# A change to a kernel

A Trainium2 kernel in Tile. Each change is traced through the code before it is run; then its result is given, and at the end why.

## The inputs

From the reference program:

~~~python
D_MODEL = 1024
BATCH = 1
SEQ = 256
DEPTH = 2
CHUNK = 64
Q_BLOCK = 128
D_FF = 2816
NORM_EPS = 1e-6
A_HEADS = 4
A_QK_DIM = 64
A_V_DIM = 2 * A_QK_DIM
A_WIDTH = A_HEADS * A_V_DIM
A_COLS = 3 * A_WIDTH
B_HEAD_DIM = 64
B_WIDTH = D_MODEL - A_WIDTH
B_HEADS = B_WIDTH // B_HEAD_DIM
B_DECAY_RANK = 64
B_A_RANK = 64
B_GATE_RANK = 128
B_VRES_RANK = 32
B_LN_EPS = 64e-5
B_COLS = 3 * B_WIDTH + B_DECAY_RANK + B_A_RANK + B_GATE_RANK
B_SPLITS = [B_WIDTH, 2 * B_WIDTH, 3 * B_WIDTH, 3 * B_WIDTH + B_DECAY_RANK,
            3 * B_WIDTH + B_DECAY_RANK + B_A_RANK]
EVEN_IN = A_COLS + B_COLS
C_HEADS = 4
C_QK_DIM = D_MODEL // C_HEADS
C_V_DIM = 2 * C_QK_DIM
C_QK_WIDTH = C_HEADS * C_QK_DIM
C_V_WIDTH = C_HEADS * C_V_DIM
ODD_IN = 2 * C_QK_WIDTH + 2 * C_V_WIDTH
N_EVEN = (DEPTH + 1) // 2
N_ODD = DEPTH // 2
kernel_name = 'hybrid_diffattn_rwkv7_retention_macaron'
~~~

The reference program's inputs, by name, type and shape:

~~~text
x: float32 [1, 256, 1024]
norms: float32 [2, 6, 1024]
ffn_wgu: float32 [2, 2, 1024, 5632]
ffn_wd: float32 [2, 2, 2816, 1024]
even_w_in: float32 [1, 1024, 3328]
even_w_out: float32 [1, 1024, 1024]
diff_lam: float32 [1, 4, 64]
diff_subln: float32 [1, 128]
rwkv_mu: float32 [1, 1792]
rwkv_vec: float32 [1, 7, 512]
rwkv_w_up: float32 [1, 64, 512]
rwkv_a_up: float32 [1, 64, 512]
rwkv_g_up: float32 [1, 128, 512]
rwkv_v0: float32 [0, 512]
rwkv_v_down: float32 [0, 512, 32]
rwkv_v_up: float32 [0, 32, 512]
odd_w_in: float32 [1, 1024, 6144]
odd_w_out: float32 [1, 2048, 1024]
~~~

## The kernel

This version passes the check below. Parts that the changes do not touch are left out, as marked.

~~~python
import math
from contextlib import ExitStack
import numpy as np
import concourse.bass as bass
import concourse.tile as tile
from concourse import mybir
F32 = mybir.dt.float32
F32R = mybir.dt.float32r
BF16 = mybir.dt.bfloat16
AF = mybir.ActivationFunctionType
ALU = mybir.AluOpType
AX = mybir.AxisListType
PSUM = bass.MemoryType.PSUM
P = 128
D = 1024
SEQ = 256
NFF = 2816
NCH = NFF // 256
EPS = 1e-6
LN_EPS = 64e-5
KW = 0.5 * math.exp(-0.5)
LAM_INIT = 0.2
NW = 8
NRAW = 3
LAG = 3
U_FFN, U_EVEN, U_ODD = 3 * NCH, 17, 32
PLAN = [("ffn", 0, 0), ("even", 0, 0), ("ffn", 0, 1), ("ffn", 1, 0), ("odd", 1, 0), ("ffn", 1, 1)]
SIZES = {"ffn": U_FFN, "even": U_EVEN, "odd": U_ODD}
def _columns(spec):
    at, n = {}, 0
    for name, w in spec:
        at[name] = (n, n + w)
        n += w
    return at, n
C0, C0_N = _columns([("ident", 128)])
CE, CE_N = _columns(
    [("sl", 64), ("mk", 256), ("m1", 64), ("eye", 64)]
    + [(f"m{b}", 64) for b in (2, 4, 8, 16, 32)]
    + [("smi", 128), ("last", 128), ("ucum", 129), ("dist", 256), ("ind", 2)]
)
CO, CO_N = _columns([("dec", 4 * 2 * 128)])
PR, PR_N = _columns(
    [("gpre", 6 * 8), ("mu_k", 4), ("mu_r", 4), ("mu_s", 3), ("k_k", 4), ("k_a", 4), ("r_k", 8)]
# ... lines 44 to 52 left out
    def put(name, v):
        a, b = CE[name]
        ce[:, a:b] = v
    put("sl", c64 < r)
    put("mk", np.concatenate([c128 > p, c128 >= p], axis=1))
    def level(b):
        return (r // (2 * b) == c64 // (2 * b)) & (r % (2 * b) >= b) & (c64 % (2 * b) < b)
# ... lines 60 to 79 left out
def _layout(inputs):
    a = {n: np.asarray(v) for n, v in inputs.items()}
    f = np.float32
    def cols(w, k_tiles=4):
        k, n = w.shape
        return w.reshape(-1, k_tiles, P, n).transpose(0, 2, 1, 3).reshape(-1, P, k_tiles * n)
    def ffn(l, j):
        gu = a["ffn_wgu"][l, j].reshape(2, 4, P, 2, NCH, 256).transpose(4, 0, 2, 1, 3, 5).reshape(NCH, 2, P, 2048)
        dn = cols(a["ffn_wd"][l, j], 2)
        out = []
        for c in range(NCH):
            out += [gu[c, 0], gu[c, 1]]
            if c:
                out.append(dn[c - 1])
        return out + [dn[NCH - 1]]
    def even():
        w, out = a["even_w_in"][0], []
        b0 = 1536
        for c in (b0 + 512, b0, None, b0 + 1024, 512, 1024, 0):
            out += list(cols(w[:, b0 + 1536 :], 8) if c is None else cols(w[:, c : c + 512]))
        return out + list(cols(a["even_w_out"][0], 2))
    def odd():
        w, out = a["odd_w_in"][0], []
        wo = list(cols(a["odd_w_out"][0], 2))
        def ch(c):
            return list(cols(w[:, c : c + 512]))
        for c in range(2):
            out += ch(c * 512) + ch(1024 + c * 512)
        for h in range(4):
            out += ch(2048 + h * 512) + ch(4096 + h * 512)
            if h:
                out += wo[2 * h - 2 : 2 * h]
        return out + wo[6:8]
    units = []
    for kind, l, j in PLAN:
        units += ffn(l, j) if kind == "ffn" else even() if kind == "even" else odd()
    wts = np.ascontiguousarray(np.stack(units))
    par = np.zeros((P, PR_N), f)
    def put(name, v):
        s, e = PR[name]
        par[: v.shape[0], s:e] = v
# ... lines 121 to 125 left out
    s, _ = PR["mu_s"]
# ... lines 127 to 132 left out
    s, _ = PR["r_k"]
# ... lines 134 to 156 left out
R_GPOST, R_MUV, R_LNW, R_LNB, R_SUB, R_LAM = 0, 6144, 6656, 7168, 7680, 7808
class Trunk:
    def __init__(self, ctx, tc, io, out, plan):
        self.tc, self.nc, self.io, self.out, self.plan = tc, tc.nc, io, out, plan
        nc = self.nc
        pool = lambda *a, **k: ctx.enter_context(tc.tile_pool(*a, **k))
        self.sb = pool(name="sb", bufs=1)
        self.raw_p = pool(name="raw", bufs=NRAW)
        self.w_p = pool(name="wsp", bufs=NW)
        self.ps_p = pool(name="ps", bufs=2, space=PSUM)
        self.mix = None
        self.ident = self.sb.tile([P, P], F32, name="ident")
        self.par = self.sb.tile([P, PR_N], F32, name="par")
        self.mhalf = self.sb.tile([P, 4], F32, name="mhalf")
        self.x = []
        for b in range(2):
            t = self.sb.tile([P, D], F32, name=f"x{b}")
# ... lines 174 to 180 left out
        self.n_units = sum(SIZES[s[0]] for s in plan)
        self.pos = [0, 0]
        self.raws, self.split, self.n_dma, self.n_split = {}, {}, 0, 0
    def col(self, name, i=0, rows=P):
        s = PR[name][0] + i
        return self.par[:rows, s : s + 1]
    def t2(self, name, n=512):
        t = self.sb.tile([P, 516], F32, tag="t2", name=name, bufs=5)
        return t if n > 512 else t[:, :n]
    def small(self, n, name, bufs=4):
        return self.sb.tile([P, n], F32, tag=name, name=name, bufs=bufs)
    def ps(self, tag, name="ps"):
        return self.ps_p.tile([P, 512], F32, tag=tag, name=name)
    def tp(self, name="tp"):
        return self.ps("tp", name)
    def row(self, tile_ap, start, n):
        self.nc.gpsimd.dma_start(out=tile_ap, in_=self.io["rows"][start : start + n].partition_broadcast(P))
    def pump(self):
        nc = self.nc
        lim = min(2 * self.n_units, 2 * min(self.pos) + NW)
        while self.n_split < lim:
            while self.n_dma < min(2 * self.n_units, self.n_split + NRAW):
                i = self.n_dma
                r = self.raw_p.tile([P, 1024], F32, tag="raw", name="raw")
# ... lines 205 to 207 left out
            i = self.n_split
            r = self.raws.pop(i)
            h = self.w_p.tile([P, 1024], F32R, tag="wh", name="wh")
            l = self.w_p.tile([P, 1024], F32R, tag="wl", name="wl")
            nc.scalar.copy(out=h, in_=r)
            nc.vector.tensor_tensor(out=l, in0=r, in1=h.bitcast(F32), op=ALU.subtract)
            self.split.setdefault(i // 2, []).append((h, l))
            self.n_split += 1
    def proj(self, ps, u, first, last, xT, width=512):
        w = self.split[u]
        xh, xl = xT
        n = 2048 // width
        k0 = 0 if first else 8 - n
        mm = self.nc.tensor.matmul
        for i in range(n):
            h, l = w[2 * i // n]
            c = slice(i % (n // 2) * width, (i % (n // 2) + 1) * width)
            kt = k0 + i
            mm(ps[:, :width], lhsT=xh[:, kt, :], rhs=h[:, c], start=first and i == 0, stop=False)
            mm(ps[:, :width], lhsT=xh[:, kt, :], rhs=l[:, c], start=False, stop=False)
            mm(ps[:, :width], lhsT=xl[:, kt, :], rhs=h[:, c], start=False, stop=last and i == n - 1)
    def outp(self, acc, u, hT, first, last):
        w = self.split[u]
        hh, hl = hT
        mm = self.nc.tensor.matmul
        for n in range(2):
            for t in range(2):
                wh, wl = w[t]
                c = slice(n * 512, n * 512 + 512)
                tt = slice(t * P, t * P + P)
                mm(acc[n], lhsT=hh[:, tt], rhs=wh[:, c], start=first and t == 0, stop=False)
                mm(acc[n], lhsT=hh[:, tt], rhs=wl[:, c], start=False, stop=False)
                mm(acc[n], lhsT=hl[:, tt], rhs=wh[:, c], start=False, stop=last and t == 1)
    def turn(self, b, src):
        nc = self.nc
        tp = self.tp()
        for t in range(2):
            nc.tensor.transpose(tp[:, t * P : (t + 1) * P], src[:, t * P : (t + 1) * P], self.ident)
        hh = self.sb.tile([P, 256], F32R, tag=f"hh{b}", name="hh", bufs=2)
        hl = self.sb.tile([P, 256], F32R, tag=f"hl{b}", name="hl", bufs=2)
        nc.scalar.copy(out=hh, in_=tp[:, :256])
        nc.vector.tensor_tensor(out=hl, in0=tp[:, :256], in1=hh.bitcast(F32), op=ALU.subtract)
        return hh, hl
    def power(self, v, eps, n=1, name="rs"):
        s = self.small(n, "pw_in")
        r = self.small(n, name, bufs=6)
        self.nc.vector.tensor_scalar(out=s, in0=v, scalar1=eps, scalar2=None, op0=ALU.add)
        self.nc.gpsimd.tensor_tensor(out=r, in0=s, in1=self.mhalf[:, :n], op=ALU.pow)
        return r
    def power2(self, v, eps, name):
        s = self.small(1, "ssv")
        r = self.small(1, name)
        self.nc.vector.scalar_tensor_tensor(
            out=s, in0=v[:, 0:1], scalar=eps, in1=v[:, 1:2], op0=ALU.add, op1=ALU.add
        )
        self.nc.gpsimd.tensor_tensor(out=r, in0=s, in1=self.mhalf[:, :1], op=ALU.pow)
        return r
    def sumsq(self, v, scale, out):
        junk = self.sb.tile([P, 512], BF16, tag="junk", name="junk")
        self.nc.scalar.activation(out=junk[:, : v.shape[1]], in_=v, func=AF.Square, scale=scale, accum_out=out)
    def pre(self, b, gi):
        nc, x = self.nc, self.x[b]
        xh = self.sb.tile([P, 8, P], F32R, tag=f"xh{b}", name="xh")
        xl = self.sb.tile([P, 8, P], F32R, tag=f"xl{b}", name="xl")
        for q in range(2):
            tp = self.tp()
            for i in range(4):
                kt = q * 4 + i
                nc.tensor.transpose(tp[:, i * P : (i + 1) * P], x[:, kt * P : (kt + 1) * P], self.ident)
            for i in range(4):
                kt = q * 4 + i
                g = self.col("gpre", gi * 8 + kt)
                t = tp[:, i * P : (i + 1) * P]
                nc.scalar.mul(out=xh[:, kt, :], in_=t, mul=g)
                nc.vector.scalar_tensor_tensor(
                    out=xl[:, kt, :], in0=t, scalar=g, in1=xh[:, kt, :].bitcast(F32), op0=ALU.mult, op1=ALU.subtract
                )
        ss = self.small(2, "ss2")
        for q in range(2):
            self.sumsq(x[:, q * 512 : q * 512 + 512], 1.0 / 32, ss[:, q : q + 1])
        return (xh, xl), self.power2(ss, EPS, f"rs{b}")
    def gpost(self, i):
        if i not in self.gp:
            t = self.sb.tile([P, D], F32, tag="gpost", name="gpost")
            self.row(t, R_GPOST + i * D, D)
            self.gp = {i: t}
        return self.gp[i]
    def post(self, b, acc, gi, half):
        nc, x = self.nc, self.x[b]
        s = 2.0 if half else 1.0
        gp = self.gpost(gi)
        ss = self.small(2, "ss2")
        yg = []
        for q in range(2):
            self.sumsq(acc[q], s / 32, ss[:, q : q + 1])
            y = self.t2("yg")
            nc.vector.tensor_tensor(out=y, in0=acc[q], in1=gp[:, q * 512 : q * 512 + 512], op=ALU.mult)
            yg.append(y)
        rs = self.power2(ss, EPS * s * s, "rsp")
        for q in range(2):
            c = slice(q * 512, q * 512 + 512)
            nc.vector.scalar_tensor_tensor(
                out=x[:, c], in0=yg[q], scalar=rs[:, 0:1], in1=x[:, c], op0=ALU.mult, op1=ALU.add
            )
    def ffn(self, b, u, l, j):
        nc = self.nc
        gi = l * 3 + 2 * j
        xT, rs = self.pre(b, gi)
        self.gpost(gi)
        acc = None
        hs, hT = {}, {}
        for c in range(NCH):
            ps = self.ps("mm")
            self.proj(ps, u, True, False, xT)
            u += 1
            yield
            if c:
                hT[c - 1] = self.turn(b, hs.pop(c - 1))
            self.proj(ps, u, False, True, xT)
            u += 1
            t = self.t2("sgh")
            sg, h = t[:, :256], t[:, 256:]
            nc.scalar.activation(out=sg, in_=ps[:, :256], func=AF.Silu, scale=rs[:, 0:1])
            nc.vector.scalar_tensor_tensor(
                out=h, in0=ps[:, 256:], scalar=rs[:, 0:1], in1=sg, op0=ALU.mult, op1=ALU.mult
            )
            hs[c] = h
            yield
            if c:
                if acc is None:
                    acc = [self.ps(f"ac{b}") for _ in range(2)]
                self.outp(acc, u, hT.pop(c - 1), c == 1, False)
                u += 1
                yield
        self.outp(acc, u, self.turn(b, hs.pop(NCH - 1)), False, True)
        self.post(b, acc, gi, True)
        yield
    def odd(self, b, u, l, j):
        nc, mx = self.nc, self.mix
        gi = l * 3 + 1
        xT, rs = self.pre(b, gi)
        self.gpost(gi)
        if "dec" not in self.shared:
            t = mx.tile([P, 4, 2, P], F32, name="dec")
# ... lines 352 to 354 left out
        sT = mx.tile([P, 4, 1 + b, P], F32, name=f"sT{b}")
        def chunk():
            nonlocal u
            ps = self.ps("mm")
            self.proj(ps, u, True, False, xT)
            u += 1
            yield ps
            self.proj(ps, u, False, True, xT)
            u += 1
            yield ps
        def turned(ps, name, bufs=1):
            z = self.t2("z")
            nc.scalar.mul(out=z, in_=ps, mul=rs[:, 0:1])
            tp = self.tp()
            for i in range(4):
                nc.tensor.transpose(tp[:, i * P : (i + 1) * P], z[:, i * P : (i + 1) * P], self.ident)
            t = mx.tile([P, 4, P], F32, tag=name, name=name, bufs=bufs)
            nc.vector.tensor_copy(out=t.rearrange("p a b -> p (a b)"), in_=tp)
            return t
        for c in range(2):
            for ps in chunk():
                yield
            qT = turned(ps, f"qT{b}")
            for ps in chunk():
                yield
            kT = turned(ps, f"kT{b}", 2)
            self.shared[f"kT{b}{c}"] = kT
            keys = [self.shared[f"kT{kb}{c}"] for kb in range(b + 1)]
            sp = self.tp("sp")
            for h in range(2):
                for kb in range(b + 1):
                    o = (h * (b + 1) + kb) * P
                    for i in range(2):
                        nc.tensor.matmul(
                            sp[:, o : o + P], lhsT=keys[kb][:, 2 * h + i, :], rhs=qT[:, 2 * h + i, :],
                            start=i == 0, stop=i == 1,
                        )
            n = 2 * (b + 1) * P
            nc.vector.tensor_tensor(
                out=sT[:, 2 * c : 2 * c + 2].rearrange("p h k i -> p (h k) i"),
                in0=sp[:, :n].rearrange("p (a i) -> p a i", i=P),
                in1=dec[:, 2 * c : 2 * c + 2, 1 - b :].rearrange("p h k i -> p (h k) i"),
                op=ALU.mult,
            )
        acc = None
        ms = {}
        def out(h):
            nonlocal u, acc
            if acc is None:
                acc = [self.ps(f"ac{b}") for _ in range(2)]
            for i in range(2):
                hT = self.turn(b, ms[h][:, i * 256 : i * 256 + 256])
                self.outp(acc, u, hT, h == 0 and i == 0, h == 3 and i == 1)
                u += 1
                if h == 3 and i == 1:
                    self.post(b, acc, gi, False)
                yield
        for h in range(4):
            for ps in chunk():
                yield
            v = mx.tile([P, 512], F32, tag=f"v{b}", name="v", bufs=3 - b)
# ... lines 416 to 423 left out
            y = mx.tile([P, 512], F32, tag=f"y{b}", name="y")
            nc.vector.tensor_scalar(out=y, in0=yp, scalar1=ry[:, 0:1], scalar2=None, op0=ALU.mult)
            for ps in chunk():
                yield
            sg = self.t2("sg")
            nc.scalar.activation(out=sg, in_=ps, func=AF.Silu, scale=rs[:, 0:1])
            m = mx.tile([P, 512], F32, tag=f"m{b}", name="m", bufs=2)
# ... lines 431 to 435 left out
    def even(self, b, u, l, j):
        nc, mx, io = self.nc, self.mix, self.io
        gi = l * 3 + 1
        xT, rs = self.pre(b, gi)
        self.gpost(gi)
        S = self.shared
        if not S:
            self.even_setup()
        mm, V = nc.tensor.matmul, nc.vector
        ce = lambda name: S["ce"][:, CE[name][0] : CE[name][1]]
        T2 = self.t2
        def chunk():
            nonlocal u
            ps = self.ps("mm")
            self.proj(ps, u, True, False, xT)
            u += 1
            yield ps
            self.proj(ps, u, False, True, xT)
            u += 1
            yield ps
        def scaled(ps, t):
            nc.scalar.mul(out=t, in_=ps, mul=rs[:, 0:1])
            return t
        def transposes(z, n):
            tp = self.tp()
            for i in range(n):
                nc.tensor.transpose(tp[:, i * P : (i + 1) * P], z[:, i * P : (i + 1) * P], self.ident)
            return tp
        def shifted(parts, name):
            zm = T2("zm", 516).rearrange("p (a t) -> p a t", a=4)
            if b:
                first = S[f"last_{name}"]
            else:
                last = S[f"last_{name}"] = mx.tile([P, 4], F32, name=f"last_{name}")
            for src, mu, omu, dst, i in parts:
                r = src.shape[0]
                nc.scalar.mul(out=zm[:r, i, 1:], in_=src, mul=mu)
                if b:
                    V.tensor_copy(out=zm[:r, i, 0:1], in_=first[:r, i : i + 1])
                else:
                    V.memset(zm[:r, i, 0:1], 0.0)
                    V.tensor_copy(out=last[:r, i : i + 1], in_=zm[:r, i, P : P + 1])
                V.scalar_tensor_tensor(
                    out=dst, in0=src, scalar=omu, in1=zm[:r, i, :P], op0=ALU.mult, op1=ALU.add
                )
        om = S["om"]
        def feature(name, mu, om_at):
            z = scaled(ps, T2("z"))
            tp = transposes(z, 4)
            d = mx.tile([P, 4, P], F32, tag=f"f{name}", name=f"f{name}")
            shifted(
                [
                    (tp[:, i * P : (i + 1) * P], self.col(mu, i), om[:, om_at + i : om_at + i + 1], d[:, i], i)
                    for i in range(4)
                ],
                name,
            )
            return d
        for ps in chunk():
            yield
        fk = feature("k", "mu_k", 0)
        for ps in chunk():
            yield
        fr = feature("r", "mu_r", 4)
        ps = self.ps("mm")
        self.proj(ps, u, True, True, xT, 256)
        u += 1
        z = T2("z")
        scaled(ps[:, :256], z[:, :256])
        tp = self.tp()
        nc.tensor.transpose(tp[:64, 0:P], z[:, 0:64], self.ident)
        nc.tensor.transpose(tp[:64, P : 2 * P], z[:, 64:128], self.ident)
        nc.tensor.transpose(tp[:, 2 * P : 3 * P], z[:, 128:256], self.ident)
        low = T2("low")[:, : 3 * P].rearrange("p (a t) -> p a t", a=3)
        shifted(
            [
# ... lines 512 to 519 left out
        sxg = mx.tile([P, P], F32, tag=f"sxg{b}", name="sxg")
        nc.scalar.activation(out=sxg, in_=low[:, 2], func=AF.Tanh, scale=0.5)
        V.tensor_scalar(out=sxg, in0=sxg, scalar1=0.5, scalar2=0.5, op0=ALU.mult, op1=ALU.add)
        ups = S["ups"]
        pw = self.tp("pw")
        mm(pw, lhsT=low[:65, 0], rhs=ups[:65, 0], start=True, stop=True)
        th = mx.tile([P, 512], F32, tag="th", name="th")
# ... lines 527 to 531 left out
        ta = mx.tile([P, 4, P], F32, tag="ta", name="ta")
        nc.scalar.activation(out=ta.rearrange("p a b -> p (a b)"), in_=pa, func=AF.Tanh, scale=0.5)
        F = self.rwkv_features(b, fk, fr, th, ta)
        yield
        for i, ps in enumerate(chunk()):
            if i == 0:
                yield
        z = scaled(ps, T2("z"))
        zv = T2("zv") if b else mx.tile([P, 512], F32, name="zv")
        V.tensor_tensor(out=zv, in0=z, in1=S["muv"], op=ALU.mult)
        pv = self.tp("pv")
        mm(pv, lhsT=ce("smi"), rhs=zv, start=True, stop=not b)
        if b:
            mm(pv, lhsT=ce("last")[96:], rhs=S["zv0"][96:], start=False, stop=True)
        S[f"zv{b}"] = zv
        v = mx.tile([P, 512], F32, tag=f"rv{b}", name="rv")
        V.tensor_tensor(out=v, in0=pv, in1=z, op=ALU.add)
        free = self.sb.tile([P, 2, 512], F32, tag=f"xl{b}", name="free")
        mr, sbuf = free[:, 0], free[:, 1]
        core = self.spawn(2 * b, self.rwkv_both(b, F, v, sxg, mr))
        yield
        kT = S["akT"]
        def turned(d, ps):
            z = scaled(ps, T2("z"))
            tp = transposes(z, 4)
            nc.scalar.copy(out=d, in_=tp.rearrange("p (a b) -> p a b", a=4))
        for ps in chunk():
            yield
        turned(kT[:, :, b * P : (b + 1) * P], ps)
        for ps in chunk():
            yield
        av = mx.tile([P, 512], F32, tag=f"av{b}", name="av")
        scaled(ps, av)
        S[f"av{b}"] = av
        for i, ps in enumerate(chunk()):
            if i == 0:
                yield
        mq = self.sb.tile([P, 8, P], F32, tag=f"xh{b}", name="mq")
        ma, qT = mq[:, 0:4], mq[:, 4:8]
        turned(qT, ps)
        att = self.spawn(1, self.attention(b, qT, kT, ma, sbuf))
        yield
        acc = None
        ma = ma.rearrange("p a b -> p (a b)")
        for i, (m, job) in enumerate(((ma, att), (ma, att), (mr, core), (mr, core))):
            while not job["done"]:
                yield "wait"
            o = (i % 2) * 256
            hT = self.turn(b, m[:, o : o + 256])
            if acc is None:
                acc = [self.ps(f"ac{1 - b}") for _ in range(2)]
            self.outp(acc, u, hT, i == 0, i == 3)
            u += 1
            if i == 3:
                self.post(b, acc, gi, False)
            yield
    def even_setup(self):
        nc, mx, S = self.nc, self.mix, self.shared
        V = nc.vector
        t = mx.tile([P, CE_N], F32, name="ce")
        nc.gpsimd.dma_start(out=t, in_=self.io["ce"])
        S["ce"] = t
        t = mx.tile([P, 3, 512], F32, name="ups")
        nc.gpsimd.dma_start(out=t, in_=self.io["ups"])
        S["ups"] = t
        S["muv"] = mx.tile([P, 512], F32, name="muv")
        self.row(S["muv"], R_MUV, 512)
        om = mx.tile([P, 20], F32, name="om")
        for name, at, n in (("mu_k", 0, 4), ("mu_r", 4, 4), ("mu_s", 8, 3)):
            s = PR[name][0]
            V.tensor_scalar(
                out=om[:, at : at + n], in0=self.par[:, s : s + n], scalar1=-1.0, scalar2=1.0, op0=ALU.mult, op1=ALU.add
            )
        s = PR["k_a"][0]
# ... lines 606 to 610 left out
        S["akT"] = mx.tile([P, 4, 2 * P], F32, name="akT")
        sub = mx.tile([P, P], F32, name="sub")
        self.row(sub, R_SUB, P)
        V.tensor_scalar(out=sub, in0=sub, scalar1=1.0 - LAM_INIT, scalar2=None, op0=ALU.mult)
        S["sub"] = sub
        lv = self.t2("lv")[:, :256]
        self.row(lv, R_LAM, 256)
        pr = self.t2("lp")[:, :128]
        l2 = self.small(2, "l2", 1)
        l3 = lv.rearrange("p (a b c) -> p a b c", a=2, b=2)
        V.tensor_tensor(
            out=pr.rearrange("p (a c) -> p a c", a=2), in0=l3[:, :, 0], in1=l3[:, :, 1], op=ALU.mult
        )
        V.tensor_reduce(out=l2, in_=pr.rearrange("p (a c) -> p a c", a=2), axis=AX.X, op=ALU.add)
        nc.scalar.activation(out=l2, in_=l2, func=AF.Exp)
        nl = mx.tile([P, 1], F32, name="nl")
        V.scalar_tensor_tensor(
            out=nl, in0=l2[:, 1:2], scalar=-LAM_INIT, in1=l2[:, 0:1], op0=ALU.add, op1=ALU.subtract
        )
        S["nl"] = nl
    def attention(self, b, qT, kT, ma, sbuf):
        nc, mx, S = self.nc, self.mix, self.shared
        V, mm = nc.vector, nc.tensor.matmul
        n = (b + 1) * P
        d0 = CE["dist"][0] + 256 - n
        dist = S["ce"][:, d0 : d0 + n]
        ss = self.small(4, "ss4")
        s = sbuf.rearrange("p (m k) -> p m k", m=2)[:, :, :n]
        for h in range(4):
            slope = 4.0 ** -(h + 1)
            sp = [self.ps(("tp", "mm")[b], "sp") for _ in range(2)]
            for m in range(2):
                r = slice(m * 64, m * 64 + 64)
                mm(sp[m][:, :n], lhsT=qT[r, h, :], rhs=kT[r, h, :n], start=True, stop=True)
            for m in range(2):
                V.scalar_tensor_tensor(
                    out=s[:, m], in0=sp[m][:, :n], scalar=0.125 / slope, in1=dist, op0=ALU.mult, op1=ALU.add
                )
            mxv = self.small(2, "mx")
            V.tensor_reduce(out=mxv, in_=s, axis=AX.X, op=ALU.max)
            V.tensor_scalar(out=mxv, in0=mxv, scalar1=-slope, scalar2=None, op0=ALU.mult)
            sm = self.small(2, "sm")
            for m in range(2):
                nc.scalar.activation(
                    out=s[:, m], in_=s[:, m], func=AF.Exp, scale=slope, bias=mxv[:, m : m + 1],
                    accum_out=sm[:, m : m + 1],
                )
            ri = self.small(2, "ri")
            V.reciprocal(out=ri, in_=sm)
            V.tensor_tensor(out=ri[:, 1:2], in0=ri[:, 1:2], in1=S["nl"], op=ALU.mult)
            V.tensor_scalar(out=s[:, 1], in0=s[:, 1], scalar1=ri[:, 1:2], scalar2=None, op0=ALU.mult)
            V.scalar_tensor_tensor(
                out=s[:, 0], in0=s[:, 0], scalar=ri[:, 0:1], in1=s[:, 1], op0=ALU.mult, op1=ALU.add
            )
            tp = self.tp()
            for i in range(b + 1):
                nc.tensor.transpose(tp[:, i * P : (i + 1) * P], s[:, 0, i * P : (i + 1) * P], self.ident)
            pT = mx.tile([P, 2, P], F32, tag="pT", name="pT")
            nc.scalar.copy(out=pT.rearrange("p a b -> p (a b)")[:, :n], in_=tp[:, :n])
            op = self.tp("op")
            for i in range(b + 1):
                mm(op[:, :P], lhsT=pT[:, i], rhs=S[f"av{i}"][:, h * P : (h + 1) * P], start=i == 0, stop=i == b)
            nc.scalar.copy(out=ma[:, h], in_=op[:, :P])
            self.sumsq(op[:, :P], P ** -0.5, ss[:, h : h + 1])
            yield
        r4 = self.power(ss, EPS, 4, "r4")
        V.tensor_tensor(out=ma, in0=ma, in1=r4[:, :, None].to_broadcast([P, 4, P]), op=ALU.mult)
        nc.gpsimd.tensor_tensor(out=ma, in0=ma, in1=S["sub"][:, None, :].to_broadcast([P, 4, P]), op=ALU.mult)
    def rwkv_both(self, b, F, v, sxg, mr):
        groups = [self.rwkv(b, g, F, v, sxg, mr) for g in range(2)]
        while groups:
            groups = [g for g in groups if next(g, "end") != "end"]
            yield
    def rwkv_features(self, b, fk, fr, th, ta):
        nc, mx, S = self.nc, self.mix, self.shared
        V, mm, A = nc.vector, nc.tensor.matmul, nc.scalar
        ce = lambda name: S["ce"][:, CE[name][0] : CE[name][1]]
        om = S["om"]
        ar = mx.tile([P, 4, 2, P], F32, tag=f"ar{b}", name="ar")
        be = mx.tile([P, 4, P], F32, tag=f"be{b}", name="be")
        ka = mx.tile([P, 4, P], F32, tag=f"ka{b}", name="ka")
        ends = mx.tile([P, 2, 4], F32, tag=f"ends{b}", name="ends")
        nd = mx.tile([P, 8], F32, tag=f"nd{b}", name="nd")
        bon = mx.tile([P, 8], F32, tag=f"bon{b}", name="bon")
        for g in range(2):
            T = slice(2 * g, 2 * g + 2)
# ... lines 697 to 700 left out
            wx = mx.tile([P, 2, P + 1], F32, tag="wx", name="wx")
            wi = mx.tile([P, 2, P + 1], F32, tag="wi", name="wi")
            A.activation(out=wx, in_=pc, func=AF.Exp, scale=-KW)
            A.activation(out=wi, in_=pc, func=AF.Exp, scale=KW)
            kk = mx.tile([P, 2, P], F32, tag="kk", name="kk")
# ... lines 706 to 734 left out
    def rwkv(self, b, g, F, v, sxg, mr):
        nc, mx, S = self.nc, self.mix, self.shared
        V, mm, A = nc.vector, nc.tensor.matmul, nc.scalar
        ce = lambda name: S["ce"][:, CE[name][0] : CE[name][1]]
        ac = lambda name: self.ps(f"ac{1 - b}", name)
        h4 = lambda tag, n=64, bufs=2: mx.tile([P, 4, n], F32, tag=tag, name=tag, bufs=bufs)
        if b == 0:
            work = mx.tile([P, 5, 4, 64], F32, tag=f"work{g}", name="work")
            w = [work[:, i] for i in range(5)]
        else:
            w = [mx.tile([P, 2, 4, 64], F32, tag=t, name="work") for t in (("th", "ta"), ("fk", "fr"))[g]]
            w = [t[:, i] for t in w for i in range(2)]
            w.append(mx.tile([P, 4, 64], F32, tag=("wx", "wi")[g], name="work"))
        ln, nt, xx, yy, pp = w
        q4 = lambda ap: ap[:, :256].rearrange("p (h c) -> p h c", h=4)
        pair = lambda name, n: [ac(name)[:, : 2 * n].rearrange("p (h c) -> p h c", h=2) for _ in range(2)]
        m4 = lambda name: ce(name)[:, None, :].to_broadcast([P, 4, 64])
        bc4 = lambda ap: ap[:, :, None].to_broadcast([P, ap.shape[1], 64])
# ... lines 753 to 755 left out
        ar, be, ka = (t[:, 2 * g : 2 * g + 2] for t in F[:3])
# ... lines 757 to 768 left out
        yield
        pt = q4(ac("pt"))
        for h in range(4):
            for c in halves:
                mm(pt[c, h], lhsT=ln[c, h], rhs=self.ident[c, c], start=True, stop=True)
        A.copy(out=nt, in_=pt)
        V.tensor_tensor(out=xx, in0=ln, in1=m4("m1"), op=ALU.mult)
        V.tensor_tensor(out=xx, in0=xx, in1=m4("eye"), op=ALU.add)
        V.transpose(out=yy, in_=xx)
        yield
        def gram(lhs, rhs, mask, name):
            t = h4(f"gram{b}", P, 3 - b)
            p = pair(name, P)
            for h in range(4):
                r, i = halves[h % 2], h // 2
                mm(p[h % 2][:, i], lhsT=lhs[r, i], rhs=rhs[r, i], start=True, stop=True)
            for h in range(2):
                V.tensor_tensor(
                    out=t[:, h::2], in0=p[h], in1=mask[:, None, :].to_broadcast([P, 2, P]), op=ALU.mult
                )
            return t
        for b2 in (2, 4, 8, 16, 32):
            p1 = q4(ac("p1"))
            for h in range(4):
                for c in halves:
                    mm(p1[c, h], lhsT=nt[c, h], rhs=xx[c, h], start=True, stop=True)
            V.tensor_tensor(out=pp, in0=p1, in1=m4(f"m{b2}"), op=ALU.mult)
            p2 = q4(ac("p2"))
            for h in range(4):
                for c in halves:
                    mm(p2[c, h], lhsT=pp[c, h], rhs=yy[c, h], start=True, stop=True)
            V.tensor_tensor(out=yy, in0=p2, in1=yy, op=ALU.add)
            if b2 < 32:
                V.transpose(out=xx, in_=yy)
            if b2 == 32:
                mt = gram(ka, ar[:, :, 0], ce("mk")[:, :P], "pm")
            yield
        nf = pp[lo]
        po = pair("po", 64)
        for h in range(4):
            r, i = halves[h % 2], h // 2
            mm(po[h % 2][lo, i], lhsT=be[r, i, lo], rhs=ar[r, i, 0, hi], start=True, stop=True)
        for h in range(2):
            A.copy(out=nf[:, h::2], in_=po[h][lo])
        s0 = None
        if b:
            sc = self.small(2, "sc")
            V.tensor_tensor(
                out=sc, in0=S["ends0"][:, 1, 2 * g : 2 * g + 2], in1=ends[:, 0, 2 * g : 2 * g + 2], op=ALU.mult
            )
            s0 = mx.tile([P, 2, 64], F32, tag="s0", name="s0", bufs=2)
            V.tensor_tensor(out=s0, in0=S[f"st{g}"], in1=bc4(sc), op=ALU.mult)
        R, Z = nt, ln
        pr = pair("pr", 64)
        for h in range(4):
            r, i = halves[h % 2], h // 2
            mm(pr[h % 2][:, i], lhsT=mt[:, h], rhs=vh(h), start=True, stop=not b)
            if b:
                mm(pr[h % 2][:, i], lhsT=ar[r, i, 0], rhs=s0[r, i], start=False, stop=True)
        for h in range(2):
            V.tensor_tensor(out=R[:, h::2], in0=pr[h], in1=bc4(nd[:, h::2]), op=ALU.mult)
        yield
        pz = q4(ac("pz"))
        for h in range(4):
            mm(pz[lo, h], lhsT=yy[lo, h], rhs=R[lo, h], start=True, stop=True)
        A.copy(out=Z[lo], in_=pz[lo])
        yield
        pf = q4(ac("pf"))
        for h in range(4):
            mm(pf[hi, h], lhsT=nf[:, h], rhs=Z[lo, h], start=True, stop=True)
# ... lines 839 to 842 left out
        yield
        pz = q4(ac("pz"))
        for h in range(4):
            mm(pz[hi, h], lhsT=yy[hi, h], rhs=R[hi, h], start=True, stop=True)
        A.copy(out=Z[hi], in_=pz[hi])
        yield
        if not b:
            st = mx.tile([P, 2, 64], F32, tag=f"st{g}", name="st")
            bt = h4(f"gram{b}", P, 3 - b)
            pt = ac("pt")
            for n, src in enumerate((be, ka)):
                for i in range(2):
                    o = (2 * n + i) * P
                    nc.tensor.transpose(pt[:, o : o + P], src[:, i], self.ident)
            A.copy(out=bt.rearrange("p a b -> p (a b)"), in_=pt)
            pst = ac("pst")[:, :P].rearrange("p (a c) -> p a c", a=2)
            for h in range(4):
                r, i = halves[h % 2], h // 2
                mm(pst[r, i], lhsT=bt[:, i, r], rhs=Z[:, h], start=True, stop=False)
                mm(pst[r, i], lhsT=bt[:, 2 + i, r], rhs=vh(h), start=False, stop=True)
            A.copy(out=st, in_=pst)
            S[f"st{g}"] = st
            S["ends0"] = ends
        gk = gram(ka, ar[:, :, 1], ce("mk")[:, P:], "pk")
        gb = gram(be, ar[:, :, 1], ce("mk")[:, P:], "pg")
        py = pair("py", 64)
        for h in range(4):
            r, i = halves[h % 2], h // 2
            mm(py[h % 2][:, i], lhsT=gk[:, h], rhs=vh(h), start=True, stop=False)
            if b:
                mm(py[h % 2][:, i], lhsT=ar[r, i, 1], rhs=s0[r, i], start=False, stop=False)
            mm(py[h % 2][:, i], lhsT=gb[:, h], rhs=Z[:, h], start=False, stop=True)
        yield
        mean = self.small(4, "mean")
        for h in range(2):
            V.tensor_reduce(out=mean[:, h::2], in_=py[h], axis=AX.X, op=ALU.add)
        V.tensor_scalar(out=mean, in0=mean, scalar1=1.0 / 64, scalar2=None, op0=ALU.mult)
        yc = xx
        for h in range(2):
            V.tensor_tensor(out=yc[:, h::2], in0=py[h], in1=bc4(mean[:, h::2]), op=ALU.subtract)
        sq = pp
        A.activation(out=sq, in_=yc, func=AF.Square, scale=0.125)
        var = self.small(4, "var")
        V.tensor_reduce(out=var, in_=sq, axis=AX.X, op=ALU.add)
        r4 = self.power(var, LN_EPS, 4, "r4")
        lnp = mx.tile([P, 2, 256], F32, tag="lnp", name="lnp")
        self.row(lnp[:, 0], R_LNW + g * 256, 256)
        self.row(lnp[:, 1], R_LNB + g * 256, 256)
        l4 = lnp.rearrange("p n (h c) -> p n h c", h=4)
        v4 = v[:, g * 256 : g * 256 + 256].rearrange("p (h c) -> p h c", h=4)
        V.tensor_tensor(out=yc, in0=yc, in1=bc4(r4), op=ALU.mult)
        bv = R
        nc.gpsimd.tensor_tensor(out=bv, in0=v4, in1=bc4(bon), op=ALU.mult)
        nc.gpsimd.tensor_tensor(out=bv, in0=bv, in1=l4[:, 1], op=ALU.add)
        V.tensor_tensor(out=yc, in0=yc, in1=l4[:, 0], op=ALU.mult)
        V.tensor_tensor(out=yc, in0=yc, in1=bv, op=ALU.add)
        pgt = ac("pgt")
        mm(pgt[:, :256], lhsT=sxg, rhs=S["ups"][:, 2, g * 256 : g * 256 + 256], start=True, stop=True)
        V.tensor_tensor(
            out=mr[:, g * 256 : g * 256 + 256], in0=pgt[:, :256], in1=yc.rearrange("p h c -> p (h c)"), op=ALU.mult
        )
        yield
    def block(self, b):
        u = 0
        for kind, l, j in self.plan:
            yield from getattr(self, kind)(b, u, l, j)
            u += SIZES[kind]
        self.nc.sync.dma_start(out=self.out[b * P : (b + 1) * P, :], in_=self.x[b])
    def spawn(self, lane, gen):
        job = {"gen": gen, "done": False}
        self.lanes[lane].append(job)
        return job
    def step_lanes(self):
        for lane in self.lanes:
            if lane:
                try:
                    next(lane[0]["gen"])
                except StopIteration:
                    lane.pop(0)["done"] = True
    def run(self):
        bounds, n = {}, 0
        for s in self.plan:
            bounds[n] = s[0]
            n += SIZES[s[0]]
        ends = {n: None}
        for at in bounds:
            if at:
                ends[at] = None
        starts = list(bounds)
        n_u = n
        gens, done, pos = [self.block(0), self.block(1)], [False, False], self.pos
        self.lanes = [[], [], []]
        waits = [False, False]
        after_even = {at + SIZES["even"] for at, kind in bounds.items() if kind == "even"}
        def ready(b):
            if done[b] or waits[b]:
                return False
            if b == 1:
                return pos[1] < pos[0] or done[0]
            ahead = pos[0] - pos[1]
            if pos[0] in ends and pos[0] not in after_even and ahead:
                return False
            lag = LAG
            for at, kind in bounds.items():
                if kind == "even" and at <= pos[0] < at + 5:
                    lag = 4
                elif at == 0 and kind == "ffn" and pos[0] < 12:
                    lag = 1 + pos[0] // 6
            return ahead < lag
        while not all(done):
            self.pump()
            order = (0, 1) if ready(0) else (1,) if ready(1) else ()
            if not order:
                waits = [False, False]
                order = (0, 1) if ready(0) else (1,) if ready(1) else ()
                self.step_lanes()
            b = order[0]
            if pos[b] in bounds:
                kind = bounds[pos[b]]
                if kind != "ffn" and self.mix is None:
                    self.mix_cm = self.tc.tile_pool(name=f"mix_{kind}", bufs=1)
                    self.mix = self.mix_cm.__enter__()
                    self.shared = {}
            try:
                if next(gens[b]) == "wait":
                    waits[b] = True
                    continue
                pos[b] += 1
                waits = [False, False]
                self.step_lanes()
                if self.mix is not None and b == 1 and bounds.get(pos[1], "ffn") == "ffn" and pos[1] in ends:
                    self.mix_cm.__exit__(None, None, None)
                    self.mix = None
            except StopIteration:
                done[b] = True
def trunk_body(tc, io, out, plan=PLAN):
    with ExitStack() as ctx:
        t = Trunk(ctx, tc, io, out, plan)
        t.run()
def kernel(**inputs):
# ... lines 983 to 986 left out
    io = {
        n[3:-5]: nc.dram_tensor(n, v.shape, mybir.dt.from_np(v.dtype), kind="ExternalInput").ap()
        for n, v in arrays.items()
    }
    out = nc.dram_tensor("out_0_dram", (SEQ, D), F32, kind="ExternalOutput").ap()
    with tile.TileContext(nc) as tc:
        trunk_body(tc, io, out)
    r = _run(nc, [arrays], core_ids=[0])
    return r.results[0]["out_0_dram"].reshape(1, SEQ, D)
~~~

## The check

Each version is built for the chip and then run in the instruction-level simulator with its race detector on. The run must end, and the outputs must be finite and agree with the reference within bounds. A version can fail by a data race, a semaphore race, a deadlock, NaN or inf, wrong values, a read of memory that it has not written, or a refusal by the build. The simulator fills memory that was never written with NaN and refuses most reads of bytes that still belong to an earlier tile. Tile gives a tile its slot at its first write; tiles of one tag take their slots in the order in which the code first writes them, while other ready work may be reordered; a deadlock over slots is found when the kernel is built.

## Change 1, to the kernel above

~~~diff
--- before.py
+++ after.py
@@ -23,6 +23,8 @@
 NW = 8
 NRAW = 3
 LAG = 3
+EV0 = 0
+LIFT = (3000, 1000, 2000)
 U_FFN, U_EVEN, U_ODD = 3 * NCH, 17, 32
 PLAN = [("ffn", 0, 0), ("even", 0, 0), ("ffn", 0, 1), ("ffn", 1, 0), ("odd", 1, 0), ("ffn", 1, 1)]
 SIZES = {"ffn": U_FFN, "even": U_EVEN, "odd": U_ODD}
@@ -95,7 +97,7 @@
     def even():
         w, out = a["even_w_in"][0], []
         b0 = 1536
-        for c in (b0 + 512, b0, None, b0 + 1024, 512, 1024, 0):
+        for c in (512, 1024, 0, b0 + 512, b0, None, b0 + 1024):
             out += list(cols(w[:, b0 + 1536 :], 8) if c is None else cols(w[:, c : c + 512]))
         return out + list(cols(a["even_w_out"][0], 2))
     def odd():
@@ -478,6 +480,24 @@
                 V.scalar_tensor_tensor(
                     out=dst, in0=src, scalar=omu, in1=zm[:r, i, :P], op0=ALU.mult, op1=ALU.add
                 )
+        kT = S["akT"]
+        def turned(d, ps):
+            z = scaled(ps, T2("z"))
+            tp = transposes(z, 4)
+            nc.scalar.copy(out=d, in_=tp.rearrange("p (a b) -> p a b", a=4))
+        for ps in chunk():
+            yield
+        turned(kT[:, :, b * P : (b + 1) * P], ps)
+        for ps in chunk():
+            yield
+        av = mx.tile([P, 512], F32, tag=f"av{b}", name="av")
+        scaled(ps, av)
+        S[f"av{b}"] = av
+        for ps in chunk():
+            yield
+        qT = mx.tile([P, 4, P], F32, tag="gram1", name="qT", bufs=2)
+        turned(qT, ps)
+        att = self.spawn(1, self.attention(b, qT, kT))
         om = S["om"]
         def feature(name, mu, om_at):
             z = scaled(ps, T2("z"))
@@ -546,38 +566,14 @@
         S[f"zv{b}"] = zv
         v = mx.tile([P, 512], F32, tag=f"rv{b}", name="rv")
         V.tensor_tensor(out=v, in0=pv, in1=z, op=ALU.add)
-        free = self.sb.tile([P, 2, 512], F32, tag=f"xl{b}", name="free")
-        mr, sbuf = free[:, 0], free[:, 1]
+        mr = self.sb.tile([P, 512], F32, tag=f"xl{b}", name="mr")
         core = self.spawn(2 * b, self.rwkv_both(b, F, v, sxg, mr))
         yield
-        kT = S["akT"]
-        def turned(d, ps):
-            z = scaled(ps, T2("z"))
-            tp = transposes(z, 4)
-            nc.scalar.copy(out=d, in_=tp.rearrange("p (a b) -> p a b", a=4))
-        for ps in chunk():
-            yield
-        turned(kT[:, :, b * P : (b + 1) * P], ps)
-        for ps in chunk():
-            yield
-        av = mx.tile([P, 512], F32, tag=f"av{b}", name="av")
-        scaled(ps, av)
-        S[f"av{b}"] = av
-        for i, ps in enumerate(chunk()):
-            if i == 0:
-                yield
-        mq = self.sb.tile([P, 8, P], F32, tag=f"xh{b}", name="mq")
-        ma, qT = mq[:, 0:4], mq[:, 4:8]
-        turned(qT, ps)
-        att = self.spawn(1, self.attention(b, qT, kT, ma, sbuf))
-        yield
         acc = None
-        ma = ma.rearrange("p a b -> p (a b)")
-        for i, (m, job) in enumerate(((ma, att), (ma, att), (mr, core), (mr, core))):
+        for i, job in enumerate((att, att, core, core)):
             while not job["done"]:
                 yield "wait"
-            o = (i % 2) * 256
-            hT = self.turn(b, m[:, o : o + 256])
+            hT = S.pop(f"att{b}{i}") if i < 2 else self.turn(b, mr[:, (i - 2) * 256 : (i - 1) * 256])
             if acc is None:
                 acc = [self.ps(f"ac{1 - b}") for _ in range(2)]
             self.outp(acc, u, hT, i == 0, i == 3)
@@ -628,24 +624,30 @@
             out=nl, in0=l2[:, 1:2], scalar=-LAM_INIT, in1=l2[:, 0:1], op0=ALU.add, op1=ALU.subtract
         )
         S["nl"] = nl
-    def attention(self, b, qT, kT, ma, sbuf):
+    def attention(self, b, qT, kT):
         nc, mx, S = self.nc, self.mix, self.shared
         V, mm = nc.vector, nc.tensor.matmul
         n = (b + 1) * P
         d0 = CE["dist"][0] + 256 - n
         dist = S["ce"][:, d0 : d0 + n]
         ss = self.small(4, "ss4")
-        s = sbuf.rearrange("p (m k) -> p m k", m=2)[:, :, :n]
-        for h in range(4):
-            slope = 4.0 ** -(h + 1)
-            sp = [self.ps(("tp", "mm")[b], "sp") for _ in range(2)]
+        ma = mx.tile([P, 4, P], F32, tag="ma", name="ma")
+        def scores(h):
+            sp = [self.ps("ac0", "sp") for _ in range(2)]
             for m in range(2):
                 r = slice(m * 64, m * 64 + 64)
                 mm(sp[m][:, :n], lhsT=qT[r, h, :], rhs=kT[r, h, :n], start=True, stop=True)
+            return sp
+        sp = scores(0)
+        for h in range(4):
+            slope = 4.0 ** -(h + 1)
+            s = mx.tile([P, 2, 256], F32, tag="gram0", name="s", bufs=3)[:, :, :n]
             for m in range(2):
                 V.scalar_tensor_tensor(
                     out=s[:, m], in0=sp[m][:, :n], scalar=0.125 / slope, in1=dist, op0=ALU.mult, op1=ALU.add
                 )
+            if h < 3:
+                sp = scores(h + 1)
             mxv = self.small(2, "mx")
             V.tensor_reduce(out=mxv, in_=s, axis=AX.X, op=ALU.max)
             V.tensor_scalar(out=mxv, in0=mxv, scalar1=-slope, scalar2=None, op0=ALU.mult)
@@ -676,6 +678,9 @@
         r4 = self.power(ss, EPS, 4, "r4")
         V.tensor_tensor(out=ma, in0=ma, in1=r4[:, :, None].to_broadcast([P, 4, P]), op=ALU.mult)
         nc.gpsimd.tensor_tensor(out=ma, in0=ma, in1=S["sub"][:, None, :].to_broadcast([P, 4, P]), op=ALU.mult)
+        m2 = ma.rearrange("p a b -> p (a b)")
+        for i in range(2):
+            S[f"att{b}{i}"] = self.turn(b, m2[:, i * 256 : i * 256 + 256])
     def rwkv_both(self, b, F, v, sxg, mr):
         groups = [self.rwkv(b, g, F, v, sxg, mr) for g in range(2)]
         while groups:
@@ -885,7 +890,7 @@
         var = self.small(4, "var")
         V.tensor_reduce(out=var, in_=sq, axis=AX.X, op=ALU.add)
         r4 = self.power(var, LN_EPS, 4, "r4")
-        lnp = mx.tile([P, 2, 256], F32, tag="lnp", name="lnp")
+        lnp = self.t2("lnp").rearrange("p (n c) -> p n c", n=2)
         self.row(lnp[:, 0], R_LNW + g * 256, 256)
         self.row(lnp[:, 1], R_LNB + g * 256, 256)
         l4 = lnp.rearrange("p n (h c) -> p n h c", h=4)
@@ -913,12 +918,11 @@
         self.lanes[lane].append(job)
         return job
     def step_lanes(self):
-        for lane in self.lanes:
+        for i, lane in enumerate(self.lanes):
             if lane:
-                try:
-                    next(lane[0]["gen"])
-                except StopIteration:
-                    lane.pop(0)["done"] = True
+                with self.tc.high_priority(LIFT[i]):
+                    if next(lane[0]["gen"], "end") == "end":
+                        lane.pop(0)["done"] = True
     def run(self):
         bounds, n = {}, 0
         for s in self.plan:
@@ -944,7 +948,7 @@
                 return False
             lag = LAG
             for at, kind in bounds.items():
-                if kind == "even" and at <= pos[0] < at + 5:
+                if kind == "even" and at <= pos[0] < at + EV0:
                     lag = 4
                 elif at == 0 and kind == "ffn" and pos[0] < 12:
                     lag = 1 + pos[0] // 6
~~~

### Trace

1. The diff, hunk by hunk.
   - Constants: `EV0`, `LIFT`.
   - `_layout.even`: column order becomes attention k, v, q, then rwkv k, r, low-rank, v.
   - `even`, first part: the three attention chunks move to the front. `qT` moves to mix tag `gram1` (2 slots), and `att` is spawned early on lane 1.
   - `even`, tail: `mr` becomes `[P, 512]` on `xl{b}`, `mq` on `xh{b}` goes, and the output loop takes attention's turned pairs from `S`.
   - `attention`: `ma` gets its own tag, `s` goes to `gram0` (3 slots), scores go to PSUM tag `ac0`, and the turn is done at the end.
   - `rwkv`: `lnp` moves to tag `t2`.
   - `step_lanes`: a priority lift per lane.
   - `ready`: the lag of 4 becomes unreachable.

2. Weights against consumers. In the attention part, offsets 512, 1024, 0 are k, v, q, and the code consumes `kT`, `av`, `qT` in that order. Next come `fk` with `b0 + 512`, `fr` with `b0`, the 256-wide low-rank unit, then `b0 + 1024` for `z` and `v`. Units are 2+2+2+2+2+1+2 = 13, plus 4 output units = 17 = `U_EVEN`. Names also match: `S["akT"]` comes from `even_setup`, and `S[f"att{b}{i}"]` is stored before `job["done"]` turns true, so the `pop` finds it.

3. Lane timing, with positions relative to the start of even. At that boundary `pos[0] in ends` makes block 0 wait, so both start level. With lag 3 the order is p0 = 1, 2, 3, then p1 = 1, p0 = 4, p1 = 2, and so on. `step_lanes` runs after every advance.
   - The seventh resume spawns `att`. For block 0 the steps fall at p0=7, p1=5, p0=8, p1=6, p0=9. The loop has four yields, so the fifth step ends the job.
   - att 1 is spawned at p1=7 and steps at p1=7, p0=10, p1=8, p0=11, p1=9, where it ends.
   - `core` for block 0 is spawned on the thirteenth resume, at p0=13; for block 1 at p1=13.

4. Do the borrowed `gram` tags collide with rwkv? Both attention jobs are fully traced by p1=9, and the first `core` starts at p0=13. Every `s` and both `qT` tiles therefore have all their readers earlier in the code than any `gram(...)` tile. Two `qT` tiles fit the two `gram1` slots, and `s` rotates through three, each finished within its step. Nothing traced after a waiting tile is needed to free it.

5. Scores on `ac0`: `sp = scores(h + 1)` is traced after both `scalar_tensor_tensor` reads of the previous pair, so two slots suffice. Block 0's FFN accumulators in `ac0` were read by `post` before even began. Block 1's rwkv, which also uses `ac0`, begins later. This closes on the order in step 3.

6. `hh{b}`/`hl{b}` have two slots. The two turns at the end of attention fill both, and the next `turn(b, ...)` is at i=2, after the `outp` calls at i=0 and i=1 have been traced. Those two calls free the slots, provided they themselves can run.

7. Now the output loop, whose timing has changed most. The lines are `for i, job in enumerate((att, att, core, core)):`, `while not job["done"]: yield "wait"`, then `acc = [self.ps(f"ac{1 - b}") for _ in range(2)]`. For b=0 the tag is `ac1`, and `ps_p` has `bufs=2`, so `acc` takes both slots. In rwkv, `ac = lambda name: self.ps(f"ac{1 - b}", name)` is also `ac1` for b=0. Can `acc` be written before block 0's rwkv is finished with `ac1`?

8. Run it. At p0=13 `core` is spawned and takes step 1. Then p1=11 gives step 2, up to the yield after `V.transpose(out=yy, in_=xx)`. With ahead = 2 < 3, block 0 resumes for p0=14. `att["done"]` has been true since p0=9, so there is no wait: `acc` is created and `self.outp(acc, u, hT, True, False)` writes both `ac1` tiles. Only then does `core` take step 3, where the loop over `b2` begins with `p1 = q4(ac("p1"))`, another `ac1` tile.
   `rwkv` has 13 printed yields (one, one, five in the loop, and six more), so about eleven steps remain, and those use `ac1` for `p1`, `p2`, `pm`, `po`, `pr`, `pz`, `pf`, `pt`, `pst`, `pk`, `pg`, `py`, `pgt`.

9. What frees `acc`? Its last readers are `self.sumsq(acc[q], ...)` and the `yg` product in `post`, called at i=3. Before that, i=2 and i=3 run `self.turn(b, mr[...])` and accumulate into `acc`. `mr` is written only by rwkv's last `V.tensor_tensor`, from `pgt` and `yc`, and `yc` descends from every `p1`/`p2` tile. So `p1` waits for a slot of `acc`, `acc` waits for `mr`, and `mr` waits for `p1`. Tiles of one tag are first written in code order, so neither `LIFT` nor any reordering can put `p1` ahead of `acc`.

10. Did the removed code prevent this? There `core` was spawned at 7 and `att` at 13. Six units at two lane steps each, plus attention's own five steps, let all 14 or so rwkv steps be traced before `acc` existed. With the order reversed, nothing makes i=0 wait for `core`. Block 1 has the same shape on `ac0`.

11. Remaining places.
    - `mr` on `xl{b}`: its first write follows the last `proj` reading `xT`, and the smaller tile fits.
    - `lnp` in `t2`: 512 of 516 columns, read within its own step.
    - New operands: attention's matmuls read SBUF and write PSUM. GpSimd still touches only `ma` and `sub` in SBUF, in keeping with the Trainium skill's PSUM page, which says that engine cannot reach PSUM.
    - Space: `ma` adds 2 KiB per partition where `lnp` gave up 2 KiB.
    - Parts of `rwkv`, `pump` and `__init__` are left out; the cycle rests on printed lines only.

12. Forecast: the certain fault is the slot cycle on `ac1`, present on every schedule and met while the kernel is being built. No earlier refusal, race or unwritten read emerges from the other hunks. The expected outcome is a deadlock.

Verdict before the run: it deadlocks (chance of passing: 4 in 100).

### Result

The version deadlocked.

~~~text
DeadlockException: Deadlock detected!
Tile gpost_4004 (needed by I-4005, InstDMACopy from kernel.py::199) is waiting for a slot of tag 'gpost' (without tag= or offset=, a tile's tag is its name) of pool 'sb' (bufs=1); all of that tag's slots are held by gpost_1709.
Tile p1_2913 (needed by I-2914, InstMatmult from kernel.py::799) is waiting for a slot of tag 'ac1' of pool 'ps' (bufs=2); all of that tag's slots are held by ps_2899, ps_2900.
Tile pt_3258 (needed by I-3259, InstMatmult from kernel.py::778) is waiting for a slot of tag 'ac0' of pool 'ps' (bufs=2); all of that tag's slots are held by ps_3186, ps_3187.
Tile wh_4088 (needed by I-4090, InstTensorCopy from kernel.py::214) is waiting for a slot of tag 'wh' (without tag= or offset=, a tile's tag is its name) of pool 'wsp' (bufs=8); all of that tag's slots are held by wh_3012, wh_3018, wh_3176, wh_3182, wh_3286, wh_3292, wh_3384, wh_3390.
Tile raw_4092 (needed by I-4093, InstDMACopy from kernel.py::207) is waiting for a slot of tag 'raw' (without tag= or offset=, a tile's tag is its name) of pool 'raw' (bufs=3); all of that tag's slots are held by raw_3382, raw_3388, raw_4086.
If the tiles on a line above must be live at the same time, raise bufs= for their tag or give some of them another tag.
  line 996, in kernel: with tile.TileContext(nc) as tc:
~~~

## Trying a fix

Steps 7 to 10 found it: `p1_2913` waits for `ac1`, held by block 0's `ps_2899` and `ps_2900`; block 1's `pt_3258` waits for `ac0`, held by `ps_3186` and `ps_3187`. `acc` must follow `core`; `rwkv` must then ensure that block 0's state is traced before block 1 reads it.

~~~diff
--- before.py
+++ after.py
@@ -571,7 +571,7 @@
         yield
         acc = None
-        for i, job in enumerate((att, att, core, core)):
-            while not job["done"]:
-                yield "wait"
+        while not (att["done"] and core["done"]):
+            yield "wait"
+        for i in range(4):
             hT = S.pop(f"att{b}{i}") if i < 2 else self.turn(b, mr[:, (i - 2) * 256 : (i - 1) * 256])
             if acc is None:
@@ -808,4 +808,6 @@
             if b2 == 32:
                 mt = gram(ka, ar[:, :, 0], ce("mk")[:, :P], "pm")
+            yield
+        while b and f"st{g}" not in S:
             yield
         nf = pp[lo]
~~~

All rwkv tiles of a block now precede its `acc`. Waiting at position 13 cuts the lead of block 0's `core` to three lane steps; `st0` and `st1` appear in its step 12, while block 1 wants them in step 8. The second loop holds block 1 for that one missing step, with no PSUM tile held. No buffer is added. The remaining risk is a fault that the deadlock hid, or one in left-out lines. Chance of passing: 84 in 100.

The patched version passed the check.

The pass confirms that the two hunks together end the slot cycle; the patched version was not run on a chip. The first cures the fault by tracing each block's rwkv before its `acc`. It gives up starting attention's output projections while `core` is still being traced. The need for the second loop rests on a count that takes the left-out lines to hold no yields; no run tested it alone.

## Why change 1 failed

The rule, from the code and the message: each of the two tags has two slots, and its tiles are first written in code order, so two tiles that hold both slots must not both have their release behind a later tile of that tag.

The earlier kernel shared the tags safely because `core` was spawned at 7 and `att` at 13, so rwkv was traced before `acc`. The output loop's order `(att, att, core, core)` no longer implies that. The `gpost`, `wh` and `raw` waits are likely consequences.

On a chip. The build stops while the instructions are being ordered, so no program exists and nothing reaches a chip.

The trace in hindsight. The cause was found. Steps 7 to 9 decided it, and the recount agrees: `att` spawned at 7 and ended at p0=9, `core` at 13, thirteen printed rwkv yields. Step 10's claim for block 1 on `ac0` is borne out by the message's `ac0` line, and the patched version passed with both blocks waiting for `core`.

Step 11 is false in "GpSimd still touches only `ma` and `sub` in SBUF": `attention` also calls `self.power`, whose `nc.gpsimd.tensor_tensor` uses `s`, `mhalf` and `r`, and rwkv's GpSimd add reads `l4`, a view of the moved `lnp`. All are SBUF tiles, so the conclusion stands. The left-out lines did not carry the verdict. The trace named no second fault, and the run showed none.

To carry over. When a change reorders work that shares a tag, replay the order in which the tag's tiles are first written, and see whether tiles that fill all its slots can be released only by work that needs a later tile of the same tag.
